# A change to a kernel

A Trainium2 kernel in Tile. Each change is traced through the code before it is run; then its result is given, and at the end why.

## The inputs

From the reference program:

~~~python
D_MODEL = 1024
BATCH = 1
SEQ = 256
DEPTH = 2
DEC_BATCH = 1
DEC_SEQ = 1024
PAST_LEN = 512
GRID_W = 64
N_REC = (DEPTH + 1) // 2
N_ATT = DEPTH // 2
POOL_WIDTH = D_MODEL // 2
POOL_WINDOWS = (2, 4, 8, 16)
POOL_GROUPS = len(POOL_WINDOWS)
POOL_GROUP_DIM = POOL_WIDTH // POOL_GROUPS
REC_WIDTH = D_MODEL // 2
REC_HEAD_DIM = 128
REC_HEADS = REC_WIDTH // REC_HEAD_DIM
CHUNK = 16
REC_IN_WIDTH = 2 * POOL_WIDTH + 5 * REC_WIDTH
REC_OUT_IN = POOL_WIDTH + REC_WIDTH
ATT_HEAD_DIM = 128
ATT_HEADS = D_MODEL // ATT_HEAD_DIM
ATT_KV_HEADS = 2
ATT_WIDTH = ATT_HEADS * ATT_HEAD_DIM
KV_WIDTH = ATT_KV_HEADS * ATT_HEAD_DIM
ATT_IN_WIDTH = 2 * ATT_WIDTH + 2 * KV_WIDTH
AXIS_DIM = ATT_HEAD_DIM // 2
Q_BLOCK = 128
ROPE_THETA = 10000.0
EPS = 1e-6
F_MIN = 1e-6
kernel_name = "hybrid_pool_hgrn2_gqa_prefix_diffusion_step"
_drawn_inputs = setup_inputs
def setup_inputs(seed: int = 0) -> dict:
    key = jax.random.key(seed)
    ks = jax.random.split(key, 21)
    f32 = jnp.float32
    def nrm(k, shape, scale):
        return jax.random.normal(k, shape, f32) * scale
    D = D_MODEL
    return {
        "x_prompt": nrm(ks[0], (BATCH, SEQ, D), 1.0),
        "x_sample": nrm(ks[1], (DEC_BATCH, DEC_SEQ, D), 1.0),
        "c": nrm(ks[2], (DEC_BATCH, D), 1.0),
        "state_hgrn": nrm(ks[3], (DEC_BATCH, N_REC, 2, REC_HEADS, REC_HEAD_DIM, REC_HEAD_DIM), 0.5),
        "cache_k": nrm(ks[4], (DEC_BATCH, N_ATT, PAST_LEN, ATT_KV_HEADS, ATT_HEAD_DIM), 1.0),
        "cache_v": nrm(ks[5], (DEC_BATCH, N_ATT, PAST_LEN, ATT_KV_HEADS, ATT_HEAD_DIM), 1.0),
        "c_ctx": nrm(ks[6], (D,), 1.0),
        "ada_w": nrm(ks[7], (DEPTH, D, 3 * D), 0.5 * D ** -0.5),
        "ada_b": nrm(ks[8], (DEPTH, 3 * D), 0.02),
        "norm_pre": 1.0 + nrm(ks[9], (DEPTH, D), 0.05),
        "norm_post": 1.0 + nrm(ks[10], (DEPTH, D), 0.05),
        "rec_w_in": nrm(ks[11], (N_REC, D, REC_IN_WIDTH), D ** -0.5),
        "rec_lb_logits": nrm(ks[12], (N_REC, 2, REC_WIDTH), 0.1),
        "rec_head_norm": 1.0 + nrm(ks[13], (N_REC, REC_HEAD_DIM), 0.05),
        "pool_w": nrm(ks[14], (N_REC, POOL_GROUPS, POOL_GROUP_DIM, POOL_GROUP_DIM), POOL_GROUP_DIM ** -0.5),
        "pool_scale": 1.0 + nrm(ks[15], (N_REC, POOL_WIDTH), 0.05),
        "rec_w_out": nrm(ks[16], (N_REC, REC_OUT_IN, D), REC_OUT_IN ** -0.5),
        "att_w_in": nrm(ks[17], (N_ATT, D, ATT_IN_WIDTH), D ** -0.5),
        "att_q_norm": 1.0 + nrm(ks[18], (N_ATT, ATT_HEAD_DIM), 0.05),
        "att_k_norm": 1.0 + nrm(ks[19], (N_ATT, ATT_HEAD_DIM), 0.05),
        "att_w_out": nrm(ks[20], (N_ATT, ATT_WIDTH, D), ATT_WIDTH ** -0.5),
    }
def setup_inputs(seed=0):
    import zlib
    import numpy as np
    out = dict(_drawn_inputs(seed))
    spreads = {}
    factors = {'state_hgrn': 8.0,
     'norm_post': 2.858,
     'rec_head_norm': 4.735,
     'pool_scale': 5.469,
     'att_q_norm': 8.0}
    for name, (base, spread) in spreads.items():
        noise = np.random.default_rng([zlib.crc32(name.encode()), seed]).standard_normal(out[name].shape)
        drawn = base * np.exp(spread * noise) if base else spread * noise
        out[name] = __import__('jax').numpy.asarray(drawn.astype(out[name].dtype))
    for name, factor in factors.items():
        out[name] = (out[name] * factor).astype(out[name].dtype)
    return out
~~~

## The kernel

This version passes the check below. Parts that the changes do not touch are left out, as marked.

~~~python
from contextlib import ExitStack
import concourse.bass as bass
import concourse.tile as tile
from concourse import mybir
from concourse._compat import with_exitstack
F32 = mybir.dt.float32
F32R = mybir.dt.float32r
I32 = mybir.dt.int32
U8 = mybir.dt.uint8
AF = mybir.ActivationFunctionType
ALU = mybir.AluOpType
AX = mybir.AxisListType
PSUM = bass.MemoryType.PSUM
DRAM = bass.MemoryType.DRAM
P = 128
D = 1024
KC = D // P
LAT = 1024
CTX = 256
TILES = ((0, 512), (512, 512), (1024, 256))
EPS = 1e-6
F_MIN = 1e-6
WINDOWS = (2, 4, 8, 16)
HEADS = 4
LEVELS = (1, 2, 4, 8, 16, 32, 64)
QHEADS = 8
HD = 128
PAST = 512
SCALE = HD ** -0.5
WPRI = 3000
CAT_US = 2.0
CAT_D = 6.0
RES_US = 2.0
MID_PB = 5
MID_P0 = 5
MID_A2 = 10
MID_PRI = 300
FPRI2 = 2000
POST_US = 3.2
FIN_ORDER = (((0,), range(8)), ((1, 2), range(3)), ((1,), range(3, 8)), ((2,), range(3, 8)))
WXB = 10
FPRI = 300
KD_US = 5.0
ROPE_US = 14.0
LEV_US = 7.0
MOD_US = 6.0
RSQRT_SEED = float(0x5F3759DF)
# ... lines 48 to 54 left out
):
    nc = tc.nc
    V, A, G, T = nc.vector, nc.scalar, nc.gpsimd, nc.tensor
    dma = nc.sync.dma_start
    cp = ctx.enter_context(tc.tile_pool(name="cp", bufs=1))
    dp = ctx.enter_context(tc.tile_pool(name="dp", bufs=1, space=DRAM))
    def const(name, src, shape):
        t = cp.tile(shape, F32, tag=name, name=name)
        dma(t, src)
        return t
# ... lines 65 to 70 left out
    def later(name, src, shape):
        t = cp.tile(shape, F32, tag=name, name=name)
        late_consts.append((t, src))
        return t
    post = later("post", npost, [P, 2, KC])
    hn = later("hn", hnorm, [P, 1])
    ps_t = later("ps_t", pool_s, [P, 4])
    inv_d = cp.tile([P, 1], F32, tag="inv_d", name="inv_d")
    V.memset(inv_d, 1.0 / D)
    one_c = cp.tile([P, 1], F32, tag="one_c", name="one_c")
    V.memset(one_c, 1.0)
    inv_h = cp.tile([P, 1], F32, tag="inv_h", name="inv_h")
    V.memset(inv_h, 1.0 / P)
    sil_c = cp.tile([P, KC, 2], F32, tag="sil_c", name="sil_c")
    A.activation(sil_c, c_raw, AF.Sigmoid)
    V.tensor_tensor(sil_c, sil_c, c_raw, op=ALU.mult)
    lo_b = cp.tile([P, 8], F32, tag="lo_b", name="lo_b")
    one_lo = cp.tile([P, 8], F32, tag="one_lo", name="one_lo")
    def lower_bounds():
        e = cp.tile([P, 8], F32, tag="lb_e", name="lb_e")
        r = cp.tile([P, 8], F32, tag="lb_r", name="lb_r")
        V.tensor_tensor(e, lbt, lbt, op=ALU.subtract)
        A.activation(e, e, AF.Exp)
        V.reciprocal(r, e)
        V.tensor_tensor(e, e, r, op=ALU.mult)
        V.tensor_tensor(lo_b, e, e, op=ALU.subtract)
        V.tensor_scalar(lo_b, lo_b, 0.0, 1.0, op0=ALU.max, op1=ALU.min)
        V.tensor_scalar(one_lo, lo_b, -1.0, 1.0, op0=ALU.mult, op1=ALU.add)
    mod = [cp.tile([P, 24, 2], F32, tag=f"mod{l}", name=f"mod{l}") for l in range(2)]
    a_pre = [cp.tile([P, KC, 2], F32, tag=f"apre{l}", name=f"apre{l}") for l in range(2)]
    g_post = [cp.tile([P, KC, 2], F32, tag=f"gpost{l}", name=f"gpost{l}") for l in range(2)]
    cat_d = [
        [[dp.tile([P, n], F32, tag=f"cat{l}_{k}_{i}", name=f"cat{l}_{k}_{i}") for i, (_, n) in enumerate(TILES)]
         for k in range(KC)] for l in range(2)
    ]
    x1_d = [[dp.tile([P, n], F32, tag=f"x1_{k}_{i}", name=f"x1_{k}_{i}") for i, (_, n) in enumerate(TILES)] for k in range(KC)]
    g_d = [[dp.tile([P, n], F32, tag=f"g_{k}_{i}", name=f"g_{k}_{i}") for i, (_, n) in enumerate(TILES)] for k in range(KC)]
    q_d = [[dp.tile([P, n], F32, tag=f"q_{k}_{i}", name=f"q_{k}_{i}") for i, (_, n) in enumerate(TILES)] for k in range(KC)]
    small = ctx.enter_context(tc.tile_pool(name="small", bufs=3))
    def rsqrt_cols(src, n, scale):
        v = small.tile([P, 16], F32, tag="rs_v", name="rs_v")[:, :n]
        V.tensor_scalar(v, src, scale, EPS, op0=ALU.mult, op1=ALU.add)
        i = small.tile([P, 16], I32, tag="rs_i", name="rs_i")[:, :n]
        t = small.tile([P, 16], F32, tag="rs_t", name="rs_t")[:, :n]
        y = small.tile([P, 16], F32, tag="rs_y", name="rs_y", bufs=4)[:, :n]
        V.tensor_scalar(i, v.bitcast(I32), 1, None, op0=ALU.logical_shift_right)
# ... lines 117 to 122 left out
    def channel_rstd(sq, n, inv, ps_sm, ps_bc, bc_tag):
        nch = n // P
        pc = ps_sm.tile([P, 16], F32, tag="sm", name="pc")[:, :nch]
        for c in range(nch):
            T.matmul(pc[:, c : c + 1], sq[:, c * P : (c + 1) * P], inv, start=True, stop=True)
        y = rsqrt_cols(pc, nch, 1.0)
        return row_bcast(y, nch, ps_bc, bc_tag)
    def row_bcast(cols, nch, ps_bc, bc_tag):
        pb = ps_bc.tile([P, 512], F32, tag=bc_tag, name="pb")
        for c in range(nch):
            T.matmul(pb[:, c * P : (c + 1) * P], cols[:, c : c + 1].to_broadcast([P, P]), ident, start=True, stop=True)
        return pb
    def mod_bias(l, jb, pm):
        V.tensor_tensor(
            mod[l][:, 4 * jb : 4 * jb + 4, :], pm,
            adab[:, l, 4 * jb : 4 * jb + 4].unsqueeze(2).to_broadcast([P, 4, 2]), op=ALU.add)
    def ada_tile(l, jb, k, pool, tag, bufs):
        raw = pool.tile([P, 512], F32, tag=tag, name="ada_raw", bufs=bufs)
        dma(raw, ada[l, k * P : (k + 1) * P, jb * 512 : (jb + 1) * 512])
        return raw
    def mod_block_pe(l, jb, raws, pool, ps_big, big_tag, ps_sm):
        pr = ps_big.tile([P, 512], F32, tag=big_tag, name="mod_row")[:2]
        for k in range(KC):
            T.matmul(pr, sil_c[:, k, :], raws(k), start=(k == 0), stop=(k == KC - 1))
        row = pool.tile([2, 512], F32, tag="mrow", name="mrow")
        A.copy(row, pr)
        pm = ps_sm.tile([P, 16], F32, tag="sm", name="pm")[:, :8].rearrange("p (j s) -> p j s", s=2)
        for j in range(4):
            T.matmul(pm[:, j, :], row[:, j * P : (j + 1) * P], ident[:2, :2], start=True, stop=True)
        mod_bias(l, jb, pm)
    def mod_block_dve(l, jb, raws, acc_tile, ps_sm):
        acc = [acc_tile(s) for s in range(2)]
        for k in range(KC):
            raw = raws(k)
            for s in range(2):
                if k == 0:
                    V.tensor_scalar(acc[s], raw, sil_c[:, k, s : s + 1], None, op0=ALU.mult)
                else:
                    V.scalar_tensor_tensor(acc[s], raw, sil_c[:, k, s : s + 1], acc[s], op0=ALU.mult, op1=ALU.add)
        mod_cols(l, jb, acc, ps_sm)
    def mod_block_act(l, jb, raws, acc_tile, tmp_tile, ps_sm):
        acc = [acc_tile(s) for s in range(2)]
        for k in range(KC):
            raw = raws(k)
            for s in range(2):
                dst = acc[s] if k == 0 else tmp_tile()
                A.activation(dst, raw, AF.Copy, scale=sil_c[:, k, s : s + 1])
                if k:
                    G.tensor_tensor(acc[s], acc[s], dst, op=ALU.add)
        mod_cols(l, jb, acc, ps_sm)
    def mod_cols(l, jb, acc, ps_sm):
        pm = ps_sm.tile([P, 16], F32, tag="sm", name="pm")[:, :8].rearrange("p (j s) -> p j s", s=2)
        for j in range(4):
            for s in range(2):
                T.matmul(pm[:, j, s : s + 1], acc[s][:, j * P : (j + 1) * P], one_c, start=True, stop=True)
        mod_bias(l, jb, pm)
    def mod_pre(l, kb):
        k = slice(4 * kb, 4 * kb + 4)
        V.scalar_tensor_tensor(
            a_pre[l][:, k, :], mod[l][:, KC + 4 * kb : KC + 4 * kb + 4, :], 1.0,
            pre[:, l, k].unsqueeze(2).to_broadcast([P, 4, 2]), op0=ALU.add, op1=ALU.mult)
    def mod_post(l):
        V.tensor_tensor(
            g_post[l], mod[l][:, 2 * KC :, :], post[:, l, :].unsqueeze(2).to_broadcast([P, KC, 2]), op=ALU.mult)
    def seq_of(i):
        return 0 if i < 2 else 1
    def prenorm_stats(l, i, xs, tp, ps_sm, ps_bc, bc_tag):
        n = TILES[i][1]
        acc = tp.tile([P, 512], F32, tag="acc", name="acc")[:, :n]
        for k in range(KC):
            if k == 0:
                A.activation(acc, xs[k], AF.Square)
            else:
                sq = tp.tile([P, 512], F32, tag="sq", name="sq")[:, :n]
                A.activation(sq, xs[k], AF.Square)
                G.tensor_tensor(acc, acc, sq, op=ALU.add)
        return channel_rstd(acc, n, inv_d, ps_sm, ps_bc, bc_tag)
    def prenorm_apply(l, i, xs, pb, hh, hl, tp, ks=range(KC)):
        n = TILES[i][1]
        s = seq_of(i)
        for k in ks:
            t = tp.tile([P, 512], F32, tag="ht", name="ht")[:, :n]
            V.scalar_tensor_tensor(t, xs[k], a_pre[l][:, k, s : s + 1], pb[:, :n], op0=ALU.mult, op1=ALU.mult)
            A.activation(hh[k], t, AF.Identity, bias=mod[l][:, k, s : s + 1])
            V.scalar_tensor_tensor(hl[k], t, mod[l][:, k, s : s + 1], hh[k].bitcast(F32), op0=ALU.add, op1=ALU.subtract)
    def alloc_h(pool, l, lazy=False):
        def high_slot(i, k, dtype=F32R):
            return pool.tile([P, TILES[i][1]], dtype, tag=f"hh{i}_{k}", name=f"hh{l}_{i}_{k}")
        hh = [[None if lazy else high_slot(i, k) for k in range(KC)] for i in range(len(TILES))]
        hl = [[None] * KC for _ in TILES]
        def low_slot(i, k, dtype):
            return pool.tile([P, TILES[i][1]], dtype, tag=f"hl{i}_{k}", name=f"hl{l}_{i}_{k}")
        return hh, hl, low_slot, high_slot
    wp = ctx.enter_context(tc.tile_pool(name="wp", bufs=1))
    def raw_w(src, name="w_raw"):
        raw = wp.tile([P, 512], F32, tag="wr", name=name, bufs=3)
        dma(raw, src)
        return raw
    def w_pair():
        return [wp.tile([P, 512], F32R, tag="wx", name=n, bufs=WXB) for n in ("w_hi", "w_lo")]
    def split_w(raw, act_hi=False, lo_eng=None, slots=w_pair):
        hi, lo = slots()
        if act_hi:
            A.copy(hi, raw)
        else:
            G.tensor_scalar(hi, raw, 1.0, 0.0, op0=ALU.mult, op1=ALU.add)
        (lo_eng or G).tensor_tensor(lo, raw, hi.bitcast(F32), op=ALU.subtract)
        return hi, lo
    hp0_cm = tc.tile_pool(name="hp0", bufs=1)
    hp0 = hp0_cm.__enter__()
    hh, hl, low0, _ = alloc_h(hp0, 0)
    class Issue:
        def __init__(self):
            self.clock = 0.0
            self.tasks = []
            self.fills = []
        def spend(self, us):
            self.clock += us
        def spawn(self, prio, gen, delay=0.0):
            self.tasks.append([self.clock + delay, prio, gen])
        def run(self):
            while self.tasks or self.fills:
# ... lines 245 to 267 left out
    def mm(out, lhsT, rhs, start, stop):
        T.matmul(out, lhsT, rhs, start=start, stop=stop)
        n = 1
        for x in out.shape[1:]:
            n *= x
        iss.spend(max(n, 256) / 2370.0 if lhsT.dtype == F32R else max(n, 128) / 600.0)
    def transpose(out, src):
        T.transpose(out, src, ident)
        iss.spend(0.11)
    def load_w(src, pri=WPRI, **kw):
        wh, wl = [], []
        for half in range(2):
            with tc.high_priority(offset=pri):
                raw = raw_w(src[:, half * 512 : (half + 1) * 512])
                hi, lo = split_w(raw, **kw)
            wh += [hi[:, k * P : (k + 1) * P] for k in range(4)]
            wl += [lo[:, k * P : (k + 1) * P] for k in range(4)]
        return wh, wl
    def proj_fill(pool, name, i, w, rh, rl, done):
        n = TILES[i][1]
        ps = pool.tile([P, 512], F32, tag="pj", name=name)[:, :n]
        for k in range(KC):
            mm(ps, w[0][k], rh[k], k == 0, False)
            mm(ps, w[0][k], rl[k], False, False)
            mm(ps, w[1][k], rh[k], False, k == KC - 1)
            if k < KC - 1:
                yield 0
        done(ps)
        yield 0
    def chunk_fills(chunks, load, first=None):
        w = first[0] if first else load(chunks[0][0])
        for j, (src, cond, tiles) in enumerate(chunks):
            while not cond():
                yield "blocked"
            nxt = load(chunks[j + 1][0]) if j + 1 < len(chunks) else None
            for make in tiles:
                yield from make(w)
            w = nxt
    iss = Issue()
    ch, cl = [[[None] * KC for _ in TILES] for _ in range(2)]
    def cat_split(i, k, raw, lo_eng):
        n = TILES[i][1]
        ch[i][k] = hp0.tile([P, n], F32R, tag=f"hh{i}_{k}", name=f"ch{i}_{k}")
        cl[i][k] = hp0.tile([P, n], F32R, tag=f"hl{i}_{k}", name=f"cl{i}_{k}")
        A.copy(ch[i][k], raw)
        lo_eng.tensor_tensor(cl[i][k], raw, ch[i][k].bitcast(F32), op=ALU.subtract)
    cat_raw, w_mid = [], []
    def phase_a(es):
        ent = es.enter_context
        rp = ent(tc.tile_pool(name="ra", bufs=1, reuse_waits="tile"))
        pj = ent(tc.tile_pool(name="a_pj", bufs=3, space=PSUM, reuse_waits="tile"))
        lv = ent(tc.tile_pool(name="a_lv", bufs=2, space=PSUM, reuse_waits="tile"))
        ms = ent(tc.tile_pool(name="a_ms", bufs=2, space=PSUM, reuse_waits="tile"))
        sm = ent(tc.tile_pool(name="a_sm", bufs=1, space=PSUM, reuse_waits="tile"))
        pw_t = rp.tile([P, 4, P], F32, tag="pw", name="pw_t")
        edge = rp.tile([P, 4, 16], F32, tag="edge", name="edge")
        masks = rp.tile([P, 7, P], U8, tag="masks", name="masks")
        ORDER = (1, 0, 2)
        seen = set()
        def has(*keys):
            return lambda: all(k in seen for k in keys)
        def r1(tag, i):
            return rp.tile([P, TILES[i][1]], F32, tag=f"{tag}_{i}", name=f"{tag}_{i}")
        def r2(tag, i):
            return rp.tile([P, 2, TILES[i][1]], F32, tag=f"{tag}_{i}", name=f"{tag}_{i}")
        def silu_evac(ps, out):
            A.activation(out, ps, AF.Sigmoid)
            V.tensor_tensor(out, ps, out, op=ALU.mult)
        def halves(ap, h):
            v = ap.rearrange("p (b two h) -> p b two h", two=2, h=h)
            return v[:, :, 0, :], v[:, :, 1, :]
        def cut(t, off, ln, lev):
            x = t[:, 0, off : off + ln]
            gap = t.ap[1][0]
            return bass.AP(x.tensor, x.offset, [list(x.ap[0]), [2 * lev, ln // (2 * lev)], [lev + gap, 2], [1, lev]])
        Q, F, VT, GT, GP, U, GOT = {}, {}, {}, {}, {}, {}, {}
        def levels(h, i):
# ... lines 345 to 358 left out
            pl = lv.tile([P, 512], F32, tag="lv", name="lv_d")[:, :n]
# ... lines 360 to 364 left out
            def kcopy(lev):
                kc = r1("KC", i)
                A.copy(kc.rearrange("p (b two h) -> p b two h", two=2, h=lev), cut(k2, 0, n, lev))
                return kc
            kc = kcopy(1)
            yield 1.0
            for li, lev in enumerate(LEVELS):
                pl = lv.tile([P, 512], F32, tag="lv", name=f"lv_{lev}")[:, :n]
# ... lines 373 to 394 left out
                else:
                    t2 = small.tile([P, 2, 4], F32, tag="tot", name="tot", bufs=6)[:, :, :nb]
# ... lines 397 to 407 left out
        def vtrans(h, i):
            n = TILES[i][1]
            yield 1.0
            vt = VT[i]
            pt = ms.tile([P, 512], F32, tag="ms", name="vtp")[:, :n]
            for c in range(n // P):
                transpose(pt[:, c * P : (c + 1) * P], vt[:, c * P : (c + 1) * P])
            A.copy(vt, pt)
            seen.add(("v", h, i))
        def s_tile(tag):
            return rp.tile([P, P], F32, tag=tag, name=tag, bufs=6 if tag == "SF" else 9)
        def step(s_prev, a_col, u, tag):
            s_new = s_tile(tag)
            with tc.high_priority(offset=FPRI):
                if s_prev is None:
                    V.tensor_copy(s_new, u)
                else:
                    V.scalar_tensor_tensor(s_new, s_prev, a_col, u, op0=ALU.mult, op1=ALU.add)
            return s_new
        def out(h, i, sf, sb):
# ... lines 428 to 434 left out
            po = ms.tile([P, 512], F32, tag="ms", name="po")[:, :n]
# ... lines 436 to 444 left out
            sq = rp.tile([P, 512], F32, tag="sq", name="sq", bufs=2)[:, :n]
# ... lines 446 to 450 left out
            pc = sm.tile([P, 16], F32, tag="sm", name="pc")[:, :nch]
# ... lines 452 to 457 left out
            pb = ms.tile([P, 512], F32, tag="ms", name="pb")[:, :n]
# ... lines 459 to 464 left out
        def finish(h):
# ... lines 466 to 473 left out
            def update(i, d):
# ... lines 475 to 477 left out
                pt = ms.tile([P, 512], F32, tag="ms", name="kt_p")[:, :n]
# ... lines 479 to 481 left out
                kt = rp.tile([P, 512], F32, tag="kt", name="kt", bufs=2)[:, :n]
# ... lines 483 to 485 left out
                pu = ms.tile([P, 512], F32, tag="ms", name="u_p")[:, :n]
# ... lines 487 to 490 left out
            def chunk(u, c):
                return u[:, c * P : (c + 1) * P]
            def back(i, u):
                for c in range(3, -1, -1):
                    cc = 4 * i + c
                    if cc > 0:
                        sb[cc - 1] = step(sb[cc], GOT[h, i][3][:, 1, c : c + 1], chunk(u, c), "SB")
            def fwd(i, u):
                for c in range(4):
                    cc = 4 * i + c
                    if cc < 7:
                        sf[cc + 1] = step(sf[cc], GOT[h, i][3][:, 0, c : c + 1], chunk(u, c), "SF")
# ... lines 503 to 505 left out
            uf1 = rp.tile([P, 512], F32, tag="UF", name="UF")
# ... lines 507 to 528 left out
        LOFF = 8
        COFF = LAT + 24
        UW = LAT + CTX + 32
        pos = (LOFF, LOFF + 512, COFF)
        def pool_tail(g):
# ... lines 534 to 537 left out
            for i in (0, 1, 2):
# ... lines 539 to 541 left out
                while st_ < w:
                    span -= st_
                    b = rp.tile([P, 528], F32, tag=f"pb{tog}", name=f"pb{tog}")[:, :span]
# ... lines 545 to 551 left out
                d = rp.tile([P, 528], F32, tag=f"pb{tog}", name="pd")[:, :n]
# ... lines 553 to 558 left out
                pp = ms.tile([P, 512], F32, tag="ms", name="pp")[:, :n]
# ... lines 560 to 566 left out
        MENG = V
        AENG = {mybir.EngineType.PE}
        def modulations():
            for l, jb in ((0, 4), (0, 5), (1, 2), (1, 0), (1, 3), (1, 1), (1, 4), (1, 5)):
                acc = [rp.tile([P, 512], F32, tag=f"macc{s}", name=f"macc{s}") for s in range(2)]
# ... lines 572 to 580 left out
                pm = sm.tile([P, 16], F32, tag="sm", name="pm")[:, :8].rearrange("p (j s) -> p j s", s=2)
# ... lines 582 to 590 left out
        def pf(oc, i, done):
            return lambda w: proj_fill(pj, f"pj_{oc}_{i}", i, w, hh[i], hl[i], done)
        def c_q(h, tiles=ORDER):
            def done(i, ps):
                Q[i] = r1("Q", i)
                silu_evac(ps, Q[i])
            cond = has(*[("got", h - 1, i) for i in range(3)]) if h else has(*[("h", i) for i in tiles])
            return w0[8 + h], cond, [pf(8 + h, i, lambda ps, i=i: done(i, ps)) for i in tiles]
        def c_f(h, d, tiles=ORDER):
            col = d * 4 + h
            def done(i, ps):
                if d == 0:
                    F[i] = r2("F", i)
                f = F[i][:, d, :]
                A.activation(f, ps, AF.Sigmoid)
                A.activation(f, f, AF.Identity, bias=lo_b[:, col : col + 1], scale=one_lo[:, col : col + 1])
                G.tensor_scalar(f, f, F_MIN, 1.0, op0=ALU.max, op1=ALU.min)
                seen.add(("f", h, d, i))
            cond = has(*[("got", h - 1, i) for i in range(3)]) if h else has(*[("h", i) for i in tiles])
            return w0[12 + col], cond, [pf(12 + col, i, lambda ps, i=i: done(i, ps)) for i in tiles]
        def c_v(h, tiles=ORDER):
            def done(i, ps):
                VT[i] = r1("V", i)
                A.copy(VT[i], ps)
                iss.spawn(2, vtrans(h, i))
            cond = has(*[("out", h - 1, i) for i in range(3)]) if h else has(*[("h", i) for i in tiles])
            return w0[20 + h], cond, [pf(20 + h, i, lambda ps, i=i: done(i, ps)) for i in tiles]
        def c_g(h):
            def done(i, ps):
                GT[i] = r1("G", i)
                silu_evac(ps, GT[i])
                seen.add(("g", h, i))
            cond = has(*[("g_used", h - 1, i) for i in range(3)]) if h else has()
            return w0[24 + h], cond, [pf(24 + h, i, lambda ps, i=i: done(i, ps)) for i in (0, 1, 2)]
        GROUPS = (3, 2, 1, 0)
        def c_u(g):
            def done(i, ps):
                if i == 0:
                    U[0] = rp.tile([P, UW], F32, tag="pu", name="pu")
                    for lo, hi in ((0, 8), (LOFF + LAT, COFF), (COFF + CTX, UW)):
                        G.memset(U[0][:, lo:hi], 0.0)
                A.copy(U[0][:, pos[i] : pos[i] + TILES[i][1]], ps)
                seen.add(("u", g, i))
            cond = has(("u_used", g + 1)) if g < 3 else has()
            return w0[g], cond, [pf(g, i, lambda ps, i=i: done(i, ps)) for i in (0, 1, 2)]
        def c_gp(g):
            def done(i, ps):
# ... lines 638 to 640 left out
                if g == 0 and i == 0:
                    raws = [t[:, j, :] for t in [r2(tag, 0) for tag in ("K2", "Q2", "F")] for j in range(2)]
                    raws += [r1(tag, 0) for tag in ("A", "V")]
                    for k in range(1, KC):
                        dma(raws[k], cat_d[0][k][0])
                        cat_split(0, k, raws[k], G)
                    cat_raw.append(raws[0])
                if g == 0 and i == 1:
                    w_mid.append(load_w(w0o[0], act_hi=True))
            cond = has(*[("gp_used", g + 1, i) for i in range(3)]) if g < 3 else has()
            return w0[4 + g], cond, [pf(4 + g, i, lambda ps, i=i: done(i, ps)) for i in (0, 1, 2)]
        SLOT_TAGS = (("K2", 0), ("Q2", 0), ("F", 0), ("K2", 1)), (("Q2", 1), ("A", 0), ("A", 1), ("V", 0), ("V", 1), ("G", 0), ("G", 1))
        def ada_load(jb, half):
            raws = []
            for tag, i in SLOT_TAGS[half]:
                if tag in ("K2", "Q2", "F"):
                    t = r2(tag, i)
                    raws += [t[:, 0, :], t[:, 1, :]]
                else:
                    raws.append(r1(tag, i))
            for k in range(KC):
                dma(raws[k], ada[0, k * P : (k + 1) * P, jb * 512 : (jb + 1) * 512])
            return raws
        X = {}
        def x_of(i, k):
            return X[i, k]
        def x_load(i):
            o, n = TILES[i]
            for k in range(KC):
                X[i, k] = low0(i, k, F32)
                dma(X[i, k], xT[:, k, o : o + n])
        def x_squares(i, acc, eng):
            n = TILES[i][1]
            for k in range(KC):
                if k == 0:
                    A.activation(acc, x_of(i, k), AF.Square)
                else:
                    sq = rp.tile([P, 512], F32, tag="sq", name="sq", bufs=2)[:, :n]
                    A.activation(sq, x_of(i, k), AF.Square)
                    eng.tensor_tensor(acc, acc, sq, op=ALU.add)
        def x_cols(i, acc):
            nch = TILES[i][1] // P
            pc = sm.tile([P, 16], F32, tag="sm", name="pc")[:, :nch]
            for c in range(nch):
                mm(pc[:, c : c + 1], acc[:, c * P : (c + 1) * P], inv_d, True, True)
            return rsqrt_cols(pc, nch, 1.0)
        def x_rows(i, y):
            n = TILES[i][1]
            pb = ms.tile([P, 512], F32, tag="ms", name="pb")[:, :n]
            for c in range(n // P):
                mm(pb[:, c * P : (c + 1) * P], y[:, c : c + 1].to_broadcast([P, P]), ident, True, True)
            return pb
        def x_apply(i, pb, ks):
            n = TILES[i][1]
            s = seq_of(i)
            def low(k, t):
                hl[i][k] = low0(i, k, F32R)
                V.scalar_tensor_tensor(
                    hl[i][k], t, mod[0][:, k, s : s + 1], hh[i][k].bitcast(F32), op0=ALU.add, op1=ALU.subtract)
            held = None
            for k in ks:
                t = rp.tile([P, 512], F32, tag="kt", name="ht", bufs=2)[:, :n]
                V.scalar_tensor_tensor(t, x_of(i, k), a_pre[0][:, k, s : s + 1], pb, op0=ALU.mult, op1=ALU.mult)
                A.activation(hh[i][k], t, AF.Identity, bias=mod[0][:, k, s : s + 1])
                if held:
                    low(*held)
                held = (k, t)
            low(*held)
        def mod_rows(jb, raws, pause, ks=range(KC), sums=None):
            pr = lv.tile([P, 512], F32, tag="lv", name="mod_row")[:2]
# ... lines 711 to 716 left out
            pm = sm.tile([P, 16], F32, tag="sm", name="pm")[:, :8].rearrange("p (j s) -> p j s", s=2)
# ... lines 718 to 726 left out
        def mod_sums(raws, acc, ks):
            for k in ks:
                for s in range(2):
                    if k == ks[0]:
                        V.tensor_scalar(acc[s], raws[k], sil_c[:, k, s : s + 1], None, op0=ALU.mult)
                    else:
                        V.scalar_tensor_tensor(
                            acc[s], raws[k], sil_c[:, k, s : s + 1], acc[s], op0=ALU.mult, op1=ALU.add)
        def small_loads():
            dma(pw_t, pool_w)
            dma(edge, edge_d)
            for t, src in late_consts:
                dma(t, src)
            for li in range(7):
                mf = rp.tile([P, 512], F32, tag="GP_1", name="mf")[:, :P]
                dma(mf, masks_d[:, li, :])
                G.tensor_scalar(masks[:, li, :], mf, 1.0, 0.0, op0=ALU.mult, op1=ALU.add)
        parts = []
        def load_more():
            for src, cond, tiles in (c_q(0, (1,)), c_f(0, 0, (1,))):
                parts.append((tiles[0], load_w(src, pri=0)))
        def opening():
            r2_ = ada_load(2, 0)
            x_load(1)
            r0_ = ada_load(0, 1)
            acc = rp.tile([P, 512], F32, tag="macc0", name="xacc")
# ... lines 753 to 759 left out
            yield from mod_rows(0, r0_, 0.0)
            pb = x_rows(1, y)
            r1_ = ada_load(1, 1)
            x_load(0)
            x_load(2)
            x_apply(1, pb, range(4))
            yield from mod_rows(3, r3_, 0.0)
            mod_pre(0, 1)
            seen.add("h1a")
            sums = [rp.tile([P, 528], F32, tag=f"pb{s}", name=f"msum{s}")[:, :512] for s in range(2)]
            mod_sums(r1_, sums, range(4, 8))
            acc0 = rp.tile([P, 512], F32, tag="macc1", name="xacc")
            x_squares(0, acc0, V)
            acc2 = rp.tile([P, 512], F32, tag="UF", name="xacc")[:, :CTX]
# ... lines 774 to 776 left out
            yield from mod_rows(1, r1_, 0.0, range(4), sums)
            x_apply(1, pb, range(4, 8))
            yield 2.0
            seen.add(("h", 1))
# ... lines 781 to 788 left out
        def opening_fill():
# ... lines 790 to 792 left out
            for j in range(3):
                if j == 2:
                    src, cond, tiles = c_f(0, 1, (1,))
                    gens.append(tiles[0](load_w(src, pri=0)))
                for _ in range(4):
                    next(gens[j])
# ... lines 799 to 801 left out
            for j in range(3):
                yield from gens[j]
                if j == 0:
                    first.append(load_w(c_v(0)[0]))
        rest = (0, 2)
        chunks = [c_v(0, (1,)), c_q(0, rest), c_f(0, 0, rest), c_f(0, 1, rest), c_v(0, rest)]
# ... lines 808 to 817 left out
        iss.spawn(9, modulations(), 70.0)
        iss.fills.append(opening_fill())
        iss.fills.append(chunk_fills(chunks, load_w, first))
        iss.run()
    AENG = {mybir.EngineType.PE, mybir.EngineType.DVE}
    with ExitStack() as es, tc.manual_schedule(engines=AENG):
        phase_a(es)
    hp_cm = tc.tile_pool(name="hp1", bufs=1, side="right", reuse_waits="tile")
    hp = hp_cm.__enter__()
    hh1, hl1, low1, high1 = alloc_h(hp, 1, lazy=True)
    MIDENG = {mybir.EngineType.PE, mybir.EngineType.DVE}
    def mid_phase(es):
        ent = es.enter_context
        rp = ent(tc.tile_pool(name="rm", bufs=1, reuse_waits="tile"))
        pj = ent(tc.tile_pool(name="m_pj", bufs=4, space=PSUM, reuse_waits="tile"))
        bc = ent(tc.tile_pool(name="m_bc", bufs=2, space=PSUM, reuse_waits="tile"))
        sm = ent(tc.tile_pool(name="m_sm", bufs=1, space=PSUM, reuse_waits="tile"))
        seen = set()
        def has(*keys):
            return lambda: all(k in seen for k in keys)
        def ring(tag, n, bufs):
            return rp.tile([P, 512], F32, tag=tag, name=tag, bufs=bufs)[:, :n]
        acc = {}
        def load_cat(i):
            for k in range(KC):
                raw = high1(i, k, F32)
                dma(raw, cat_d[0][k][i])
                cat_split(i, k, raw, V)
                yield CAT_US
        Y = {}
        def y_of(i, k):
            return Y[i, k]
        def out_done(o, i, ps):
# ... lines 851 to 853 left out
            if o == 0:
                acc[i] = ring("acc", n, 3)
                A.activation(acc[i], ps, AF.Square)
            else:
                sq = ring("sq", n, 2)
                A.activation(sq, ps, AF.Square)
                V.tensor_tensor(acc[i], acc[i], sq, op=ALU.add)
            if o == KC - 1:
                iss.spawn(1 + i, post_chain(i))
        def stats(src, n):
            nch = n // P
            pc = sm.tile([P, 16], F32, tag="sm", name="pc")[:, :nch]
            for c in range(nch):
                mm(pc[:, c : c + 1], src[:, c * P : (c + 1) * P], inv_d, True, True)
            with tc.high_priority(offset=MID_PRI):
                y = rsqrt_cols(pc, nch, 1.0)
            yield MID_PB
            pb = bc.tile([P, 512], F32, tag="bc", name="pb")[:, :n]
            for c in range(nch):
                mm(pb[:, c * P : (c + 1) * P], y[:, c : c + 1].to_broadcast([P, P]), ident, True, True)
            return pb
        def post_chain(i):
            o_, n = TILES[i]
            s = seq_of(i)
            yield MID_P0
            pb = yield from stats(acc[i], n)
            a2 = ring("acc", n, 3)
            for k in range(KC):
                y = y_of(i, k)
                xr = high1(i, k, F32)
                dma(xr, xT[:, k, o_ : o_ + n])
                V.scalar_tensor_tensor(y, y, g_post[0][:, k, s : s + 1], pb, op0=ALU.mult, op1=ALU.mult)
                V.tensor_tensor(y, y, xr, op=ALU.add)
                dma(x1_d[k][i], y)
                if k % 2:
                    yield RES_US
                if k == 0:
                    A.activation(a2, y, AF.Square)
                else:
                    sq = ring("sq", n, 2)
                    A.activation(sq, y, AF.Square)
                    V.tensor_tensor(a2, a2, sq, op=ALU.add)
            yield MID_A2 + n / 32.0
            pb = yield from stats(a2, n)
            for k in range(KC):
                y = y_of(i, k)
                t = ring("ht", n, 2)
                V.scalar_tensor_tensor(t, y, a_pre[1][:, k, s : s + 1], pb, op0=ALU.mult, op1=ALU.mult)
                hh1[i][k] = high1(i, k)
                A.activation(hh1[i][k], t, AF.Identity, bias=mod[1][:, k, s : s + 1])
                hl1[i][k] = low1(i, k, F32R)
                V.scalar_tensor_tensor(
                    hl1[i][k], t, mod[1][:, k, s : s + 1], hh1[i][k].bitcast(F32), op0=ALU.add, op1=ALU.subtract)
                if k % 2:
                    yield RES_US
            yield 2.0
            seen.add(("h", i))
        def g_done(o, i, ps):
            n = TILES[i][1]
            sg = ring("sg", n, 2)
            A.activation(sg, ps, AF.Sigmoid)
            V.tensor_tensor(sg, ps, sg, op=ALU.mult)
            dma(g_d[o][i], sg)
        def po(o, i):
            return lambda w: proj_fill(pj, f"po_{i}_{o}", i, w, ch[i], cl[i], lambda ps: out_done(o, i, ps))
        def pg(o, i):
            return lambda w: proj_fill(pj, f"pg_{i}_{o}", i, w, hh1[i], hl1[i], lambda ps: g_done(o, i, ps))
        iss.spawn(9, (x for i in (2, 1) for x in load_cat(i)), CAT_D)
        chunks = []
        for tiles in ((0,), (2, 1)):
            chunks += [(w0o[o], has(), [po(o, i) for i in tiles]) for o in range(KC)]
        for tiles in ((0,), (2, 1)):
            cond = has(*[("h", i) for i in tiles])
            chunks += [(w1g[o], cond, [pg(o, i) for i in tiles]) for o in range(KC)]
        iss.fills.append(chunk_fills(chunks, lambda src: load_w(src, act_hi=True), w_mid))
        iss.run()
    with ExitStack() as es, tc.manual_schedule(engines=MIDENG):
        mid_phase(es)
    hp0_cm.__exit__(None, None, None)
    kvp = tc.tile_pool(name="kv", bufs=1, reuse_waits="tile")
    kv = kvp.__enter__()
    NKC = (PAST + LAT) // P
    slot = lambda tag, n: kv.tile([P, n], F32R, tag=tag, name=tag)
# ... lines 937 to 944 left out
    VSPLIT = 7
    VLEFT = 1
    BENG = {mybir.EngineType.PE}
    vwork = [(i, c) for i in range(3) for c in range(TILES[i][1] // P)]
    def load_block(col):
        whs, wls = [], []
        for kk in range(KC // 2):
            with tc.high_priority(offset=WPRI):
                raw = raw_w(w1q[col, :, kk * 512 : (kk + 1) * 512])
                hi, lo = split_w(raw, act_hi=True, lo_eng=V if kk % 2 else G)
            whs += [hi[:, :256], hi[:, 256:]]
            wls += [lo[:, :256], lo[:, 256:]]
        return whs, wls
    def tok_steps(ps, i, c, w):
        s = slice(c * P, (c + 1) * P)
        for k in range(KC):
            mm(ps, hh1[i][k][:, s], w[0][k], k == 0, False)
            mm(ps, hh1[i][k][:, s], w[1][k], False, False)
            mm(ps, hl1[i][k][:, s], w[0][k], False, k == KC - 1)
            yield 0
    def v_store(i, c, ps, raw):
        vc = NKC + c if i == 2 else PAST // P + 4 * i + c
        if i == 2:
            A.copy(raw, ps)
            dma(nv[c * P : (c + 1) * P, :], raw)
        A.copy(vh[vc], ps)
        V.tensor_tensor(vl[vc], ps, vh[vc].bitcast(F32), op=ALU.subtract)
    def phase_b(es):
        ent = es.enter_context
        rp = ent(tc.tile_pool(name="rb", bufs=2, reuse_waits="tile"))
        pj = ent(tc.tile_pool(name="b_pj", bufs=5, space=PSUM, reuse_waits="tile"))
        tr = ent(tc.tile_pool(name="b_tr", bufs=3, space=PSUM, reuse_waits="tile"))
        seen = set()
        def has(*keys):
            return lambda: all(k in seen for k in keys)
        rc = rp.tile([P, 8, HD], F32, tag="rc", name="rc", bufs=1)
        dma(rc, rope_c)
        rs = rp.tile([P, 8, HD], F32, tag="rs", name="rs", bufs=1)
        dma(rs, rope_s)
        qn_t = rp.tile([P, HD], F32, tag="qn", name="qn_t", bufs=1)
        dma(qn_t, qn.to_broadcast([P, HD]))
        V.tensor_scalar(qn_t, qn_t, SCALE, None, op0=ALU.mult)
        kn_t = rp.tile([P, HD], F32, tag="kn", name="kn_t", bufs=1)
        dma(kn_t, kn.to_broadcast([P, HD]))
        def t256(tag, bufs=2):
            return rp.tile([P, 256], F32, tag=tag, name=tag, bufs=bufs)
# ... lines 991 to 1004 left out
        def heads_t(z):
            pt = tr.tile([P, 512], F32, tag="tr", name="tr")
            for j in range(2):
                s = slice(j * P, (j + 1) * P)
                transpose(pt[:, s], z[:, s])
            return pt
        def k_store(z, dst_h, dst_l, off):
            pt = heads_t(z)
            for j in range(2):
                s = slice(j * P, (j + 1) * P)
                d = slice(off, off + P)
                A.copy(dst_h[j][:, d], pt[:, s])
                V.tensor_tensor(dst_l[j][:, d], pt[:, s], dst_h[j][:, d].bitcast(F32), op=ALU.subtract)
        def cache():
            for c in range(PAST // P):
                kraw = t256("kraw", 1)
                dma(kraw, ck[:, c, :])
                vraw = t256("vraw", 1)
                dma(vraw, cv[:, c, :])
                G.tensor_scalar(vh[c], vraw, 1.0, 0.0, op0=ALU.mult, op1=ALU.add)
                G.tensor_tensor(vl[c], vraw, vh[c].bitcast(F32), op=ALU.subtract)
                yield 6.0
                k_store(kraw, kth, ktl, c * P)
        def normed(b, i, zs, ss):
# ... lines 1029 to 1031 left out
            if b < 4:
                qe = [rp.tile([P, 512], F32, tag=f"qe{j}", name=f"qe{j}")[:, : nch * P] for j in range(2)]
            ready = []
            for c in range(nch):
# ... lines 1036 to 1040 left out
                if b == 4 and i == 2:
                    dma(nk[c * P : (c + 1) * P, :], z)
                ready.append(rope(z, 4 * i + c) if i < 2 else z)
            yield ROPE_US
            for c in range(nch):
# ... lines 1046 to 1059 left out
        def block(b):
            def make(i):
                def gen(w):
                    nch = TILES[i][1] // P
                    zs = []
                    ss = small.tile([P, 8], F32, tag="ss", name="ss")[:, : 2 * nch]
                    for c in range(nch):
                        ps = pj.tile([P, 512], F32, tag="pj", name=f"tok_{b}_{i}_{c}")[:, :256]
# ... lines 1068 to 1072 left out
                        V.tensor_reduce(
                            ss[:, 2 * c : 2 * c + 2], sq.rearrange("p (h d) -> p h d", d=HD), axis=AX.X, op=ALU.add)
                        zs.append(z)
                        yield 0
                    iss.spawn(b, normed(b, i, zs, ss))
                return gen
            return b, has(), [make(i) for i in range(3)]
        def vgen(i, c):
            def gen(w):
                ps = pj.tile([P, 512], F32, tag="pj", name=f"v_{i}_{c}")[:, :256]
                yield from tok_steps(ps, i, c, w)
                v_store(i, c, ps, None)
                vw.append(w)
            return gen
        vw = []
        iss.spawn(9, cache(), 10.0)
        chunks = [block(b) for b in range(5)] + [(5, has(), [vgen(i, c) for i, c in vwork[:VSPLIT]])]
        iss.fills.append(chunk_fills(chunks, load_block))
        iss.run()
        return vw[0]
# ... lines 1093 to 1095 left out
    def phase_c(es):
        ent = es.enter_context
        rp = ent(tc.tile_pool(name="rc", bufs=2, reuse_waits="tile"))
        ss = ent(tc.tile_pool(name="c_s", bufs=4, space=PSUM, reuse_waits="tile"))
        pt_p = ent(tc.tile_pool(name="c_pt", bufs=2, space=PSUM, reuse_waits="tile"))
        po_p = ent(tc.tile_pool(name="c_po", bufs=2, space=PSUM, reuse_waits="tile"))
        def head_setup(i, h):
# ... lines 1103 to 1110 left out
            q = wp.tile([P, 512], F32, tag="wr", name="q", bufs=3)[:, :n]
            dma(q, q_d[h][i])
            g = rp.tile([P, 512], F32, tag="g", name="g", bufs=3)[:, :n]
            dma(g, g_d[h][i])
            qh = rp.tile([P, 512], F32R, tag="qh", name="qh")[:, :n]
            ql = rp.tile([P, 512], F32R, tag="ql", name="ql")[:, :n]
            G.tensor_scalar(qh, q, 1.0, 0.0, op0=ALU.mult, op1=ALU.add)
            G.tensor_tensor(ql, q, qh.bitcast(F32), op=ALU.subtract)
            sums = small.tile([P, 4, 3], F32, tag="sums", name="sums")
            return dict(i=i, h=h, n=n, kvh=kvh, groups=groups, kh=kh, kl=kl, vb=vb, g=g, qh=qh, ql=ql, sums=sums)
        def units(hd):
            if len(hd["groups"]) > 1:
                return [[(qc, gi, ko, kn_, 0) for gi, (ko, kn_) in enumerate(hd["groups"])]
                        for qc in range(hd["n"] // P)]
            return [[(qc, 0, 0, CTX, qc) for qc in range(hd["n"] // P)]]
        def unit_setup(hd, parts):
            rows = parts[-1][4] + 1
            u = dict(hd=hd, parts=parts, rows=rows, sps=[])
            u["mx"] = small.tile([P, 4], F32, tag="mx", name="mx")
            u["p"] = rp.tile([P, 1536], F32, tag="p", name="p", bufs=2)
            return u
        def score_part(u, x):
# ... lines 1133 to 1136 left out
            ps = ss.tile([P, 512], F32, tag="s", name="s_ps")[:, :kn_]
# ... lines 1138 to 1142 left out
            else:
                V.tensor_reduce(u["mx"][:, x : x + 1], ps, axis=AX.X, op=ALU.max)
            u["sps"].append(ps)
        def expo_bias(u):
            u["nm"] = u["mx"]
            if u["rows"] == 1:
                u["nm"] = small.tile([P, 1], F32, tag="nm", name="nm")
                V.tensor_reduce(u["nm"], u["mx"][:, : len(u["parts"])], axis=AX.X, op=ALU.max, negate=True)
        def expo_part(u, x):
            qc, gi, ko, kn_, row = u["parts"][x]
            o = x * 512 if u["rows"] == 1 else x * CTX
            A.activation(u["p"][:, o : o + kn_], u["sps"][x], AF.Exp, bias=u["nm"][:, row : row + 1],
                         accum_out=u["hd"]["sums"][:, qc, gi : gi + 1])
        def transpose_part(u, x):
            hd = u["hd"]
            if "pth" not in hd:
                if not late:
                    hp_cm.__exit__(None, None, None)
                    rt_cm = tc.tile_pool(name="rt", bufs=2, side="right", reuse_waits="tile")
                    late.append(fin_stack.enter_context(rt_cm))
                for t in ("pth", "ptl"):
                    if hd["i"] < 2:
                        hd[t] = [late[0].tile([P, 4, 512], F32R, tag=f"{t}{gi}", name=f"{t}{gi}")
                                 for gi in range(len(hd["groups"]))]
                    else:
                        pc = wp.tile([P, 512], F32R, tag="wx", name=t, bufs=WXB)
# ... lines 1169 to 1173 left out
            pt = pt_p.tile([P, 512], F32, tag="pt", name="pt")
# ... lines 1175 to 1180 left out
            if gi == 2:
                pc = wp.tile([P, 512], F32, tag="wr", name="pc", bufs=3)
# ... lines 1183 to 1189 left out
        def low_part(u):
            if u["lo"] is not None:
                u["lo"]()
                u["lo"] = None
        def totals(hd):
            n = hd["n"]
            nq = n // P
            if len(hd["groups"]) > 1:
                tot = small.tile([P, 4], F32, tag="stot", name="stot")[:, :nq]
# ... lines 1199 to 1201 left out
            rcol = small.tile([P, 4], F32, tag="rcol", name="rcol")[:, :nq]
            V.reciprocal(rcol, tot)
            rd = dp.tile([n], F32, tag=f"rd{hd['h']}_{hd['i']}", name=f"rd{hd['h']}_{hd['i']}")
            dma(rd.rearrange("(c p) -> p c", p=P), rcol)
            rb = wp.tile([P, 512], F32, tag="wr", name="rb", bufs=3)[:, :n]
            dma(rb, rd.unsqueeze(0).to_broadcast([P, n]))
            G.tensor_tensor(hd["g"], hd["g"], rb, op=ALU.mult)
        def values(hd):
# ... lines 1210 to 1212 left out
            def part(j, q):
                if j == 0 and q == 0:
                    hd["po"] = po_p.tile([P, 512], F32, tag="po", name="po")[:, :n]
# ... lines 1216 to 1233 left out
        def v_items(i, c):
            def steps():
                ps = po_p.tile([P, 512], F32, tag="po", name=f"v_{i}_{c}")[:, :256]
                yield from tok_steps(ps, i, c, vw)
                raw = wp.tile([P, 512], F32, tag="wr", name="vraw", bufs=3)[:, :256] if i == 2 else None
                v_store(i, c, ps, raw)
            g = steps()
            return [lambda: next(g)] * KC + [lambda: next(g, None)]
# ... lines 1242 to 1245 left out
        for j in range(len(work) + 1):
# ... lines 1247 to 1258 left out
            e = [lambda x=x: expo_part(cur, x) for x in range(ns)]
            low = [lambda: low_part(prev)] if prev else []
            take = -(-len(fill) // max(left, 1))
            pv, fill = fill[:take], fill[take:]
            left -= 1
            half = (len(pv) + 1) // 2
            seq = t[:1] + s[:1] + low + s[1:] + ([lambda: expo_bias(cur)] if cur else [])
            seq += t[1:2] + low + e[:1] + pv[:half] + t[2:] + e[1:] + pv[half:]
            for op in seq:
# ... lines 1268 to 1280 left out
    def cat_load(i, raw, hi, lo, k):
        dma(raw, cat_d[1][k][i])
        A.copy(hi, raw)
        V.tensor_tensor(lo, raw, hi.bitcast(F32), op=ALU.subtract)
        fh[i].append(hi)
        fl[i].append(lo)
    def wide(i):
        quad = lambda tag, dt: late[0].tile([P, 4, 512], dt, tag=tag, name=f"{tag}_{i}")
        raws = [quad("pth0", F32), quad("ptl0", F32)]
        his = [quad("pth1", F32R), quad("ptl1", F32R)]
        los = [quad("pth2", F32R), quad("ptl2", F32R)]
        fh[i], fl[i] = [], []
        for k in range(KC):
            cat_load(i, *[x[k // 4][:, k % 4, :] for x in (raws, his, los)], k)
    def first():
        wide(0)
        w_first.append(load_w(w1o[0], act_hi=True))
# ... lines 1298 to 1300 left out
    def fin_phase(es):
        ent = es.enter_context
        rp = ent(tc.tile_pool(name="rf", bufs=1, reuse_waits="tile"))
        pj = ent(tc.tile_pool(name="f_pj", bufs=4, space=PSUM, reuse_waits="tile"))
        bc = ent(tc.tile_pool(name="f_bc", bufs=2, space=PSUM, reuse_waits="tile"))
        sm = ent(tc.tile_pool(name="f_sm", bufs=1, space=PSUM, reuse_waits="tile"))
        def ring(tag, n, bufs):
            return rp.tile([P, 512], F32, tag=tag, name=tag, bufs=bufs)[:, :n]
# ... lines 1309 to 1311 left out
        for k in range(KC):
            n = TILES[2][1]
            raw = rp.tile([P, n], F32, tag="craw", name="craw", bufs=3)
            hi, lo = [rp.tile([P, n], F32R, tag=f"{t}2_{k}", name=f"{t}2_{k}") for t in ("ch", "cl")]
            cat_load(2, raw, hi, lo, k)
        quads = {i: [late[0].tile([P, 4, 512], F32, tag=t, name=f"y_{i}") for t in ("pth0", "ptl0")] for i in range(2)}
        y2, xr2 = [[rp.tile([P, 2, TILES[2][1]], F32, tag=f"{t}{o}", name=f"{t}{o}") for o in range(KC // 2)]
# ... lines 1319 to 1321 left out
        def post_chain(i):
# ... lines 1323 to 1326 left out
            pc = sm.tile([P, 16], F32, tag="sm", name="pc")[:, :nch]
# ... lines 1328 to 1332 left out
            pb = bc.tile([P, 512], F32, tag="bc", name="pb")[:, :n]
# ... lines 1334 to 1364 left out
        def loader(key):
            return w_first.pop() if w_first else load_w(w1o[key[0]], act_hi=True)
        def po(o, i):
            return lambda w: proj_fill(pj, f"po_{i}_{o}", i, w, fh[i], fl[i], lambda ps: done(o, i, ps))
# ... lines 1369 to 1374 left out
_INS = ["xT", "cT", "ada", "ada_b", "npre", "npost", "w0", "lb", "hnorm", "pool_w", "pool_s", "w0o",
        "w1q", "w1g", "w1o", "qn", "kn", "ck", "cv", "st", "ident", "masks", "rope_c", "rope_s", "edge"]
_OUTS = [("yT", (P, KC, LAT + CTX)), ("nst", (2, HEADS, P, P)), ("nk", (CTX, 256)), ("nv", (CTX, 256))]
# ... lines 1378 to 1383 left out
        same = (idx[:, None] // (2 * h)) == (idx[None, :] // (2 * h))
# ... lines 1385 to 1434 left out
def kernel(**inputs):
# ... lines 1436 to 1441 left out
    for name in _INS:
        a = data[name]
        arrays[f"in_{name}"] = a
        args.append(nc.dram_tensor(f"in_{name}", a.shape, mybir.dt.from_np(a.dtype), kind="ExternalInput").ap())
    for name, shape in _OUTS:
        args.append(nc.dram_tensor(f"out_{name}", shape, F32, kind="ExternalOutput").ap())
# ... lines 1448 to 1458 left out
~~~

## The check

Each version is built for the chip and then run in the instruction-level simulator with its race detector on. The run must end, and the outputs must be finite and agree with the reference within bounds. A version can fail by a data race, a semaphore race, a deadlock, NaN or inf, wrong values, a read of memory that it has not written, or a refusal by the build. The simulator fills memory that was never written with NaN and refuses most reads of bytes that still belong to an earlier tile. Tile gives a tile its slot at its first write; tiles of one tag take their slots in the order in which the code first writes them, while other ready work may be reordered; a deadlock over slots is found when the kernel is built.

## Change 1, to the kernel above

~~~diff
--- before.py
+++ after.py
@@ -30,10 +30,10 @@
 WPRI = 3000
 CAT_US = 2.0
 CAT_D = 6.0
-RES_US = 2.0
+RES_US = 1.5
 MID_PB = 5
 MID_P0 = 5
-MID_A2 = 10
+MID_A2 = 4
 MID_PRI = 300
 FPRI2 = 2000
 POST_US = 3.2
@@ -893,19 +893,24 @@
                     sq = ring("sq", n, 2)
                     A.activation(sq, y, AF.Square)
                     V.tensor_tensor(a2, a2, sq, op=ALU.add)
-            yield MID_A2 + n / 32.0
+            yield MID_A2
             pb = yield from stats(a2, n)
-            for k in range(KC):
-                y = y_of(i, k)
-                t = ring("ht", n, 2)
-                V.scalar_tensor_tensor(t, y, a_pre[1][:, k, s : s + 1], pb, op0=ALU.mult, op1=ALU.mult)
-                hh1[i][k] = high1(i, k)
-                A.activation(hh1[i][k], t, AF.Identity, bias=mod[1][:, k, s : s + 1])
+            def low(k, t):
                 hl1[i][k] = low1(i, k, F32R)
                 V.scalar_tensor_tensor(
                     hl1[i][k], t, mod[1][:, k, s : s + 1], hh1[i][k].bitcast(F32), op0=ALU.add, op1=ALU.subtract)
+            held = []
+            for k in range(KC):
+                t = ring("ht", n, 2)
+                V.scalar_tensor_tensor(t, y_of(i, k), a_pre[1][:, k, s : s + 1], pb, op0=ALU.mult, op1=ALU.mult)
+                hh1[i][k] = high1(i, k)
+                A.activation(hh1[i][k], t, AF.Identity, bias=mod[1][:, k, s : s + 1])
+                if held:
+                    low(*held)
+                held = (k, t)
                 if k % 2:
                     yield RES_US
+            low(*held)
             yield 2.0
             seen.add(("h", i))
         def g_done(o, i, ps):
~~~

### Trace

1. The diff, in order.
 - `RES_US = 2.0` becomes `1.5`, and `MID_A2 = 10` becomes `4`. These are host-side pacing numbers used by the `post_chain` generators in `mid_phase`.
 - `yield MID_A2 + n / 32.0` becomes `yield MID_A2`: 26 becomes 4 for n = 512, and 18 becomes 4 for n = 256.
 - The second normalisation loop is reordered. `low(k, t)` allocates `hl1[i][k]` and runs the subtracting DVE instruction. It now runs one trip late, through `held`. Tags touched are `ht` (2 slots, [P, 512] F32), `hh{i}_{k}` and `hl{i}_{k}` in pool `hp1`; the `pb` bank is read. The last `low` follows the loop.

2. Values and names. `low` closes over `i` and `s` of its own generator and takes `k` and `t` as arguments. Trip 0 has `held = []`, which is false. Trip 1 runs `low(0, t0)`, trip 4 runs `low(3, t3)`, trip 7 runs `low(6, t6)`, and after the loop `low(7, t7)` runs. Each reads `hh1[i][k]` after its activation in the same or the preceding trip. All eight `hl1` entries exist before `seen.add(("h", i))`. Operands, engines and dtypes are unchanged. The arithmetic closes.

3. Can one chain alone exhaust `ht`? `t = ring("ht", n, 2)` is first written at trip k while t(k-1) still waits for its `low`. t(k-2) had its `low` in trip k-1, earlier on the DVE. Two tiles are live and there are two slots, so trip 2 takes t0's slot after `low(0, t0)`. A lone chain closes at exactly two slots, with none to spare.

4. Where is a tile held across a yield? `held = (k, t)` precedes `if k % 2: yield RES_US`. So at k = 1, 3, 5 and 7 the generator leaves with t1, t3, t5 or t7 still lacking its `low`. Previously `low` was issued before the yield, so no `ht` tile was outstanding then. The question is whether another `post_chain` can enter its own second loop during such a yield.

5. What that would produce. `tc.manual_schedule(engines=MIDENG)` covers PE and DVE, so DVE instructions keep the order in which the generators issue them. Suppose chain 2 is suspended holding t5 and chain 1 starts:
 - DVE writes chain 1's t0 into the other slot.
 - `A.activation` reads it; `held` is empty, so no `low` is issued.
 - Trip 1 asks for another `ht` tile before `low(0, t0)`.

 The live tiles are chain 2's t5, whose `low` comes when chain 2 resumes, and chain 1's t0, whose `low` comes after the t1 write. Both releasing instructions sit behind the write that needs a slot, on the same DVE queue. That is a cycle however slots are chosen.

6. Do the chains overlap? `for tiles in ((0,), (2, 1))` puts `po(7, 2)` directly before `po(7, 1)`, so `post_chain(2)` is spawned one projection before `post_chain(1)`. That projection has 24 matmuls at 512/2370 = 0.216 us, 5.2 us in all. A fill step is three matmuls, 0.65 us. Chain 0 was spawned about 62 us before that pair completed. Its delays are 5 + 5 + 6 + 4 + 5 + 6 + 2 = 33 us plus rounding, so it is finished and `pg` for tile 0 can fill the time.

7. A hand clock from the spawn of chain 2 at 0, with tasks resumed between fill steps once their wake time passes. The body of `run` is left out, so the exact tie order is not fixed by these lines.
 - Chain 2: statistics at about 5.2 (two fp32 matmuls, 0.43 us), `pb` at 10.8 to 12.1, first-loop pieces near 12.1, 14.0, 15.9 and 18.1, loop end near 20.1.
 - Its `yield MID_A2` of 4 puts the second statistics near 24.6 to 25.0. After `MID_PB` its second `pb` is near 31.5.
 - Chain 2's second loop has pieces near 31.5 (k = 0, 1), 33.4 (2, 3), 35.4 (4, 5) and 37.5 (6, 7). The trailing `low(7, t7)` is near 39.
 - Chain 1: spawned at 5.2, statistics near 10.8, `pb` near 17.3 to 18.1, first-loop pieces near 18.1, 20.1, 22.0 and 23.9, loop end near 25.7.
 - After 4 us its statistics are near 30.2, and after `MID_PB` its `pb` is near 36.7 to 37.5. It then runs k = 0 and 1 at once.

 Chain 1 enters near 37.5, inside chain 2's span of 31.5 to 39. On this clock it enters while chain 2 holds t5. A tie resolved the other way has chain 2 issue its last piece first and hold t7 instead. Either way a tile is held.

8. How did the earlier constants behave? With 18 us for chain 2 and 26 us for chain 1, the separation was the spawn offset plus 8 us, about 13 to 15 us. The second loop took 8 us plus rounding, so the loops hardly met. Had they met, no `ht` tile would have been awaiting a `low` over a yield. Dropping `n / 32.0` removes the extra 8 us exactly when holding is introduced.

9. Could slack save it? Escape needs chain 1 to start its second loop after chain 2's trailing `low`, about 1.5 us later than found, or the hidden `run` to keep one chain going to its end. The printed yields say chains are suspended and resumed by clock, and `spawn` stores a wake time and a priority. Chain 1's priority 2 against chain 2's 3 does not hold chain 1 back if the lower number goes first.

10. Remaining places. `bc` has 2 banks, and each of the two chains keeps at most one live `pb`, so that count closes. `acc` has 3 slots, and the second statistics matmul still waits by data on `a2`; the shorter `MID_A2` can stall the PE but reads nothing early. `hl{i}_{k}` tags are distinct per tile and k, so delayed first writes change no order within a tag. `y_of(i, k)` is read before any later reuse. No race appears, since Tile places the waits.

11. Weighing. The only fault found is the `ht` shortage: two slots, one tile carried over a yield, and a second chain needing two more. The clock puts chain 1's first two trips inside chain 2's second loop, with a margin of a microsecond or more. The residual doubt is the unseen body of `run`. The forecast is a slot deadlock, found when the kernel is built.

Verdict before the run: it deadlocks (chance of passing: 14 in 100).

### Result

The version deadlocked.

~~~text
DeadlockException: Deadlock detected!
Tile ht_7825 (needed by I-7826, InstTensorScalarPtr from kernel.py::905) is waiting for a slot of tag 'ht' (without tag= or offset=, a tile's tag is its name) of pool 'rm' (bufs=2); all of that tag's slots are held by ht_7791, ht_7821.
Tile sg_7983 (needed by I-7984, InstActivation from kernel.py::919) is waiting for a slot of tag 'sg' (without tag= or offset=, a tile's tag is its name) of pool 'rm' (bufs=2); all of that tag's slots are held by sg_7875, sg_7942.
Tile w_hi_8065 (needed by I-8067, InstTensorCopy from kernel.py::226) is waiting for a slot of tag 'wx' of pool 'wp' (bufs=10); all of that tag's slots are held by w_hi_7948, w_hi_7954, w_hi_7989, w_hi_7995, w_hi_8059, w_lo_7949, w_lo_7955, w_lo_7990, w_lo_7996, w_lo_8060.
Tile w_raw_8197 (needed by I-8198, InstDMACopy from kernel.py::219) is waiting for a slot of tag 'wr' of pool 'wp' (bufs=3); all of that tag's slots are held by w_raw_8063, w_raw_8127, w_raw_8133.
If the tiles on a line above must be live at the same time, raise bufs= for their tag or give some of them another tag.
  line 1453, in kernel: with tile.TileContext(nc, schedule_with_timeline_sim=True) as tc:
~~~

## Trying a fix

Steps 4 and 5 found it. ht_7825, needed by I-7826 at line 905, is one chain's trip-1 t; ht_7821 is its t0 and ht_7791 the other chain's held tile. The repair must empty held before the yield; a third slot would take space.

~~~diff
--- before.py
+++ after.py
@@ -910,6 +910,7 @@
                 held = (k, t)
                 if k % 2:
+                    low(*held)
+                    held = []
                     yield RES_US
-            low(*held)
             yield 2.0
             seen.add(("h", i))
~~~

Each pair now issues both low calls before its yield, so any chain that enters finds only tiles whose releases stand earlier on the DVE, and two slots suffice. The stagger within each pair and the shorter delays stay. Trip 7 empties held before seen is set. No space is added. The sg, wx and wr lines likely follow from the stopped DVE. The remaining risk is a second fault from the shorter delays in lines left out. Chance of passing: 90 in 100.

The patched version passed the check.

The pass confirms that the `ht` shortage was the fault and the check found no second one behind it; the patched version was not run on a chip. The patch cures the fault. It gives up the delay of an odd trip's `low` past its yield; the delay within a pair and the new `RES_US` and `MID_A2` stay. `x_apply` has the same `held` but no yield in its loop, so it needs no mending.

## Why change 1 failed

A tile that crosses a yield counts against its tag's slots in every generator that can run meanwhile. With fixed order on the DVE, a releasing instruction issued after the waiting write cannot free the slot. The rule comes from `bufs` of the tag, `tc.manual_schedule(engines=MIDENG)` and the build's message. Before the change, each trip issued the subtracting instruction before its yield, so a suspended chain kept no unreleased `ht` tile.

On a chip. The build stops while the instructions are being ordered, so no program exists and nothing reaches a chip.

The trace in hindsight. The forecast was right. Steps 4 and 5 decided it, and they hold.

Recounted: the old waits were 26 and 18, a gap of 8; a 512-wide projection is 24 × 0.216 = 5.2; chain 0's delays sum to 33.

Steps 7 and 9 rest on a hand clock, since the body of `run` is left out. The result settles that the loops overlapped, but not whether t5 or t7 was held, nor the times. The message does not name the chains. Step 10 names no second fault, and the patched version's pass shows none.

To carry over. When a generator's loop is reordered so that a tile's last reader comes after a yield, count the slots of that tag over all generators that can be suspended at once together with the one that runs meanwhile, not over one alone, and check whether the releasing instruction sits behind the waiting write on an engine with fixed order.
